# A change to a kernel

A Trainium2 kernel in Tile for eight cores. Each change is traced through the code before it is run; then its result is given, and at the end why.

## The inputs

From the reference program:

~~~python
D_MODEL = 1024
BATCH = 1
SEQ = 256
DEPTH = 1
MOBA_HEAD_DIM = 64
MOBA_HEADS = (D_MODEL // 2) // MOBA_HEAD_DIM
MOBA_WIDTH = MOBA_HEADS * MOBA_HEAD_DIM
MOBA_BLOCK = 256
MOBA_TOPK = 3
Q_BLOCK = 128
GLA_HEADS = 4
GLA_VAL_DIM = (D_MODEL // 2) // GLA_HEADS
GLA_KEY_DIM = GLA_VAL_DIM // 2
GLA_VWIDTH = GLA_HEADS * GLA_VAL_DIM
GLA_KWIDTH = GLA_HEADS * GLA_KEY_DIM
GLA_GATE_RANK = 16
GLA_GATE_TAU = 16.0
GLA_CHUNK = 64
MIX_WIDTH = MOBA_WIDTH + GLA_VWIDTH
IN_COLS = 3 * MOBA_WIDTH + 2 * GLA_KWIDTH + 2 * GLA_VWIDTH + GLA_GATE_RANK
D_FF = 256 * ((8 * D_MODEL // 3 + 255) // 256)
CONV_WIDTH = 3
ROPE_THETA = 10000.0
EPS = 1e-6
kernel_name = "hymba_moba_gla_convglu"
_drawn_inputs = setup_float32
def setup_float32(seed: int = 0) -> dict:
    key = jax.random.key(0)
    ks = jax.random.split(key, 16)
    f32 = jnp.float32
    D, L = D_MODEL, DEPTH
    nrm = lambda k, shape, fan: jax.random.normal(k, shape, f32) * (fan ** -0.5)
    return {
        "x": jax.random.normal(ks[0], (BATCH, SEQ, D), f32),
        "attn_norm_g": 1.0 + 0.02 * jax.random.normal(ks[1], (L, D), f32),
        "w_in": nrm(ks[2], (L, D, IN_COLS), D),
        "w_gate_up": nrm(ks[3], (L, GLA_GATE_RANK, GLA_KWIDTH), GLA_GATE_RANK),
        "b_gate": 0.1 * jax.random.normal(ks[4], (L, GLA_KWIDTH), f32),
        "gla_norm_g": 1.0 + 0.02 * jax.random.normal(ks[5], (L, GLA_HEADS, GLA_VAL_DIM), f32),
        "w_out": nrm(ks[6], (L, MIX_WIDTH, D), MIX_WIDTH),
        "ffn_norm_g": 1.0 + 0.02 * jax.random.normal(ks[7], (L, D), f32),
        "w_ffn_up": nrm(ks[8], (L, D, 2 * D_FF), D),
        "conv_w": nrm(ks[9], (L, CONV_WIDTH, 2 * D_FF), CONV_WIDTH),
        "conv_b": 0.02 * jax.random.normal(ks[10], (L, 2 * D_FF), f32),
        "w_ffn_down": nrm(ks[11], (L, D_FF, D), D_FF),
        "final_norm_g": 1.0 + 0.02 * jax.random.normal(ks[12], (D,), f32),
    }
def setup_float32(seed=0):
    import zlib
    import numpy as np
    out = dict(_drawn_inputs(seed))
    spreads = {}
    factors = {'attn_norm_g': 2.83,
     'b_gate': 3.184,
     'gla_norm_g': 6.462,
     'ffn_norm_g': 4.105,
     'conv_b': 4.192,
     'final_norm_g': 2.892}
    for name, (base, spread) in spreads.items():
        noise = np.random.default_rng([zlib.crc32(name.encode()), seed]).standard_normal(out[name].shape)
        drawn = base * np.exp(spread * noise) if base else spread * noise
        out[name] = __import__('jax').numpy.asarray(drawn.astype(out[name].dtype))
    for name, factor in factors.items():
        out[name] = (out[name] * factor).astype(out[name].dtype)
    return out
def setup_inputs():
    return {k: jnp.asarray(v).astype(jnp.bfloat16) for k, v in setup_float32(0).items()}
~~~

## The kernel

This version passes the check below.

~~~python
import contextlib
import numpy as np
import ml_dtypes
import concourse.bass as bass
from concourse import mybir
BF = mybir.dt.bfloat16
F32 = mybir.dt.float32
AF = mybir.ActivationFunctionType
OP = mybir.AluOpType
AX = mybir.AxisListType
RG = [list(range(8))]
S = 256
EPS = 1e-6
FT = [(0, 128), (128, 128), (256, 96)]
def input_shard_spec():
    ax = ("core_a", "core_b", "hbm")
    return {"w_out": (None, None, ax), "w_ffn_down": (None, ax, None)}
def _consts():
    bf = ml_dtypes.bfloat16
    p = np.arange(128)[:, None]
    n = np.arange(128)[None, :]
    dup = (p % 64 == n % 64).astype(np.float32)
    pos = np.arange(S, dtype=np.float64)[None, :]
    d = np.arange(128)[:, None] % 64
    inv = 1.0 / (10000.0 ** ((d % 32) / 32.0))
    ang = pos * inv
    cs = np.where(p < 64, np.cos(ang), np.where(d < 32, -np.sin(ang), np.sin(ang)))
    sel = [(4 * (p % 16) + q == np.arange(64)[None, :]).astype(np.float32) for q in range(4)]
    k = np.arange(64)
    blk = np.where(k[:, None] // 4 == k[None, :] // 4, 1.0 / 1024, 0.0).astype(np.float32)
    return (np.concatenate([dup, cs], 1).astype(bf),
            np.concatenate(sel, 1).astype(bf), blk)
def kernel(tc, ins, outs):
    nc = tc.nc
    dcs_np, sel_np, blk_np = _consts()
    dcs_d = nc.inline_tensor(dcs_np, name="c_dcs")
    sel_d = nc.inline_tensor(sel_np, name="c_sel")
    blk_d = nc.inline_tensor(blk_np, name="c_blk")
    pe, ve, ac, gp, sy = nc.tensor, nc.vector, nc.scalar, nc.gpsimd, nc.sync
    w_in = ins["w_in"][0].rearrange("(k p) c -> p k c", p=128)
    x_d = ins["x"][0]
    ET = mybir.EngineType
    with tc.sbuf_pool(name="sb", bufs=1) as P, tc.psum_pool(name="ps", bufs=1) as Q, \
            tc.manual_schedule(engines={ET.PE, ET.Activation, ET.DVE, ET.SP, ET.Pool}), contextlib.ExitStack() as stack:
        def sb(shape, dt, name):
            return P.tile(shape, dt, name=name)
        def ps(shape, dt, name, bank):
            return Q.tile(shape, dt, name=name, tag=f"b{bank}")
        xin = [sb([128, 1024], BF, f"x{i}") for i in range(2)]
        prm = sb([8, 128], BF, "prm")
        dcs = sb([128, 384], BF, "dcs")
        wA = sb([128, 8, 16], BF, "wA")
        wB = sb([128, 8, 2, 64], BF, "wB")
        wD = sb([128, 8, 2, 128], BF, "wD")
        wC = sb([128, 8, 4, 64], BF, "wC")
        gup = sb([17, 64], BF, "gup")
        gB = sb([128, 64], BF, "gB")
        sy.dma_start(out=xin[0][:], in_=x_d[0:128, :])
        pid = sy.partition_id()
        o64 = pid * 64
        hh = pid // 2
        oth = (hh * 4 + 1 - pid) * 64
        ac.dma_start(out=prm[:], in_=ins["attn_norm_g"][0].rearrange("(k p) -> k p", p=128))
        ac.dma_start(out=xin[1][:], in_=x_d[128:256, :])
        ac.preload_act_table_set("natural_log_exp_and_others")
        sy.dma_start(out=wA[:], in_=w_in[:, :, 3072:3088])
        sy.dma_start(out=wB[:, :, 0, :], in_=w_in[:, :, bass.ds(hh * 64 + 1536, 64)])
        sy.dma_start(out=wB[:, :, 1, :], in_=w_in[:, :, bass.ds(hh * 64 + 1792, 64)])
        sy.dma_start(out=gup[0:16, :], in_=ins["w_gate_up"][0][:, bass.ds(hh * 64, 64)])
        sy.dma_start(out=gup[16:17, :], in_=ins["b_gate"][:, bass.ds(hh * 64, 64)])
        sy.dma_start(out=wD[:, :, 1, 0:64], in_=w_in[:, :, bass.ds(o64 + 512, 64)])
        sy.dma_start(out=dcs[:], in_=dcs_d[:])
        sy.dma_start(out=wD[:, :, 0, 0:64], in_=w_in[:, :, bass.ds(o64, 64)])
        sy.dma_start(out=wC[:, :, 0, :], in_=w_in[:, :, bass.ds(o64 + 2560, 64)])
        sy.dma_start(out=wC[:, :, 1, :], in_=w_in[:, :, bass.ds(o64 + 2048, 64)])
        sy.dma_start(out=wC[:, :, 2, :], in_=w_in[:, :, bass.ds(oth + 2048, 64)])
        sy.dma_start(out=wC[:, :, 3, :], in_=w_in[:, :, bass.ds(o64 + 1024, 64)])
        gcol = sb([128, 1], BF, "gcol")
        sy.dma_start(out=gB[:], in_=ins["gla_norm_g"].rearrange("o h d -> o (h d)")[0, bass.ds(o64, 64)].partition_broadcast(128))
        wO = sb([128, 8, 128], BF, "wO")
        wo_d = ins["w_out"][0].rearrange("(s r q) d -> s q r d", s=2, q=64)
        for s in range(2):
            sy.dma_start(out=wO[s * 64:(s + 1) * 64], in_=wo_d[s])
        sy.dma_start(out=gcol[:], in_=ins["ffn_norm_g"].rearrange("o d -> d o")[bass.ds(pid * 128, 128), :])
        cvr = sb([8, 352], BF, "cvr")
        sy.dma_start(out=cvr[0:6, :], in_=ins["conv_w"][0].rearrange("j (h c) -> (j h) c", h=2)[:, bass.ds(pid * 352, 352)])
        sy.dma_start(out=cvr[6:8, :], in_=ins["conv_b"].rearrange("o (h c) -> (o h) c", h=2)[:, bass.ds(pid * 352, 352)])
        wU = [sb([128, 4, 2, 352], BF, f"wU{k}") for k in range(2)]
        wu_d = ins["w_ffn_up"][0].rearrange("(k p) (h c) -> p k h c", p=128, h=2)
        def load_up(k, h):
            sy.dma_start(out=wU[k][:, :, h, :], in_=wu_d[:, k * 4:k * 4 + 4, h, bass.ds(pid * 352, 352)])
        load_up(0, 0)
        load_up(0, 1)
        load_up(1, 0)
        load_up(1, 1)
        wF = sb([128, 3, 1024], BF, "wF")
        wf_d = ins["w_ffn_down"][0]
        sel = sb([128, 256], BF, "sel")
        blk = sb([64, 64], F32, "blk")
        fg = sb([64, 256], BF, "fg")
        dup, cs = dcs[:, 0:128], dcs[:, 128:384]
        one = sb([128, 128], BF, "one")
        ve.memset(one[:], 1.0)
        wrm = sb([128, 512], BF, "wrm")
        ve.memset(wrm[:], 0.0)
        eps = sb([128, 1], F32, "eps")
        ve.memset(eps[:], EPS)
        inv1k = sb([128, 1], BF, "inv1k")
        ve.memset(inv1k[:], 1.0 / 1024)
        lr = sb([17, 256], BF, "lr")
        ve.memset(lr[:], 1.0)
        c18 = sb([128, 192], BF, "c18")
        ve.memset(c18[:], 0.125)
        ident = sb([128, 128], BF, "ident")
        U = sb([128, 128], BF, "U")
        Bm = sb([128, 128], BF, "Bm")
        Dm = sb([128, 128], BF, "Dm")
        mneg = sb([128, 128], BF, "mneg")
        kh = sb([128, 4, 256], BF, "kh")
        msk = sb([128, 2, 192], BF, "msk")
        hs = [sb([128, 2, 258], BF, f"hs{t}") for t in range(3)]
        xz = [sb([128, 8, 16, 4], BF, f"xz{a}") for a in range(2)]
        xsl = sb([128, 2, 128], BF, "xsl")
        cR = sb([128, 256], F32, "cR")
        R = sb([128, 256], F32, "R")
        gp.affine_select(ident[:], one[:], [[1, 128]], OP.is_equal, 0.0, base=0, channel_multiplier=-1)
        gp.affine_select(U[:], one[:], [[1, 128]], OP.is_ge, 0.0, base=0, channel_multiplier=-1)
        gp.affine_select(Bm[:], one[:], [[32, 4], [0, 32]], OP.is_ge, 0.0, base=15, channel_multiplier=-1)
        gp.tensor_tensor(Dm[:], U[:], Bm[:], OP.subtract)
        gp.affine_select(mneg[:], wrm[:, 0:128], [[-1, 128]], OP.is_ge, 1e30, base=0, channel_multiplier=1)
        for h in range(4):
            ve.memset(kh[:, h], 0.0)
        gp.tensor_copy(wD[:, :, 1, 64:96], wD[:, :, 1, 32:64])
        gp.tensor_copy(wD[:, :, 1, 96:128], wD[:, :, 1, 0:32])
        gp.tensor_copy(wD[:, :, 0, 64:96], wD[:, :, 0, 32:64])
        gp.tensor_copy(wD[:, :, 0, 96:128], wD[:, :, 0, 0:32])
        for r in range(2):
            gp.affine_select(msk[:, r, 0:128], c18[:, 0:128], [[64, 4], [1, 32]], OP.is_ge, 0.0, base=32 * r,
                             channel_multiplier=-1)
            gp.affine_select(msk[:, r, 128:192], c18[:, 0:64], [[64, 2], [1, 32]], OP.is_ge, 0.0, base=32 * r,
                             channel_multiplier=-1)
        for t in range(3):
            gp.memset(hs[t][:, :, 0:2], 0.0)
        for a in range(2):
            gp.memset(xz[a][:], 0.0)
        def warm(n, bank):
            w = ps([128, 512], F32, f"wm{nc.next_id()}", bank)
            for _ in range(n):
                pe.matmul(w[:], lhsT=wrm[:, 0:128], rhs=wrm[:], start=True, stop=True)
        warm(4, 5)
        ss = sb([128, 2], F32, "ss")
        rs = sb([128, 2], F32, "rs")
        junk = sb([128, 1024], BF, "junk")
        xT = sb([128, 8, 256], BF, "xT")
        gat = sb([128, 8], F32, "gat")
        pg = ps([128, 8], BF, "pg", 7)
        pxT = [[ps([128, 4, 128], BF, f"pxT{i}{b}", ((0, 1), (3, 4))[i][b]) for b in range(2)] for i in range(2)]
        pxU = ps([128, 2, 128], BF, "pxU", 6)
        def tr(i, k):
            pe.transpose(pxU[:, k - 6, :] if i == 1 and k >= 6 else pxT[i][k // 4][:, k % 4, :], xin[i][:, k * 128:(k + 1) * 128], ident[:])
        def ev(i, b):
            ve.tensor_tensor(xT[:, 4 * b:4 * b + 4, i * 128:(i + 1) * 128], pxT[i][b][:],
                             gat[:, 4 * b:4 * b + 4].unsqueeze(2).to_broadcast([128, 4, 128]), OP.mult)
        pe.transpose(pg[:], prm[0:8, :], ident[0:8, 0:8])
        ve.tensor_copy(gat[:], pg[:])
        for i in range(2):
            for k in range(8):
                tr(i, k)
            ac.activation(junk[:], xin[i][:], AF.Square, accum_out=ss[:, i:i + 1])
        ev(0, 0)
        ev(0, 1)
        ev(1, 0)
        ve.tensor_tensor(xT[:, 4:6, 128:256], pxT[1][1][:, 0:2, :],
                         gat[:, 4:6].unsqueeze(2).to_broadcast([128, 2, 128]), OP.mult)
        def evk(k):
            ac.activation(xT[:, k, 128:256], pxU[:, k - 6, :], AF.Copy, scale=gat[:, k:k + 1])
        lms = sb([128, 2], F32, "lms")
        rs16 = sb([128, 2], BF, "rs16")
        nrs = sb([128, 2], F32, "nrs")
        ac.activation(lms[:], ss[:], AF.Ln, bias=eps[:], scale=1.0 / 1024)
        evk(6)
        ac.activation(rs16[:], lms[:], AF.Exp, scale=-0.5)
        evk(7)
        ac.activation(rs[:], lms[:], AF.Exp, scale=-0.5)
        R_p = ps([128, 256], F32, "R_p", 7)
        lz = ps([16, 256], F32, "lz", 2)
        def lzm(i, ks):
            for k in ks:
                pe.matmul(lz[:, i * 128:(i + 1) * 128], lhsT=wA[:, k, :], rhs=xT[:, k, i * 128:(i + 1) * 128],
                          start=(k == 0), stop=(k == 7))
        lzm(0, range(8))
        lzm(1, range(4))
        for i in range(2):
            pe.matmul(R_p[:, i * 128:(i + 1) * 128], lhsT=rs16[:, i:i + 1].to_broadcast([128, 128]), rhs=ident[:], start=True, stop=True)
        lzm(1, range(4, 8))
        ac.copy(R[:], R_p[:])
        ve.tensor_tensor(lr[0:16, :], lz[:], R[0:16, :], OP.mult)
        qk = [ps([128, 256], F32, f"qk{s}", (2, 4)[s]) for s in range(2)]
        def proj(s, ks):
            for k in ks:
                pe.matmul(qk[s][:], lhsT=wD[:, k, s, :], rhs=xT[:, k, :], start=(k == 0), stop=(k == 7))
        gqk = ps([128, 256], F32, "gqk", 3)
        def gproj(ks):
            for k in ks:
                pe.matmul(gqk[:], lhsT=wB[:, k].rearrange("p s c -> p (s c)"), rhs=xT[:, k, :], start=(k == 0), stop=(k == 7))
        za = sb([128, 2, 64], F32, "za")
        q2 = sb([128, 256], BF, "q2")
        k2 = sb([128, 256], BF, "k2")
        kr = sb([128, 256], BF, "kr")
        ls = sb([128, 2, 2, 64], BF, "ls")
        gqs = sb([128, 256], BF, "gqs")
        rf = sb([128, 4], F32, "rf")
        qx = sb([128, 256], BF, "qx")
        kx = sb([128, 4, 256], BF, "kx")
        qh = sb([128, 256], BF, "qh")
        mx = sb([128, 2], F32, "mx")
        sm = sb([128, 2], F32, "sm")
        pr = sb([128, 384], BF, "pr")
        vn = sb([128, 2, 192], BF, "vn")
        ex = sb([128, 2, 64], F32, "ex")
        gs = sb([128, 2, 64], F32, "gs")
        AT = sb([128, 6, 2, 32], BF, "AT")
        ATf = AT[:].rearrange("p j r t -> p (j r t)")
        osq = sb([128, 2, 128], BF, "osq")
        ors = sb([128, 2], F32, "ors")
        yn = sb([128, 2, 128], BF, "yn")
        yT = sb([128, 256], BF, "yT")
        pt = sb([128, 384], BF, "pt")
        hv = [slice(i * 128, (i + 1) * 128) for i in range(2)]
        Y = sb([128, 8, 256], BF, "Y")
        X1 = sb([128, 8, 256], BF, "X1")
        SSs = [sb([128, 8], F32, f"SS{i}") for i in range(2)]
        xr = sb([128, 8, 32], BF, "xr")
        drs = [sb([128, 1024], BF, f"drecv{a}") for a in range(2)]
        FGs = [sb([64, 8, 256], BF, f"FG{a}") for a in range(2)]
        cc = stack.enter_context(tc.collective(
            replica_groups=RG, shared_outs=[t[:] for t in (Y, X1, *SSs, xr, *drs, *FGs)], sems=16))
        gproj(range(5))
        zn = ps([128, 2, 64], F32, "zn", 7)
        for i in range(2):
            pe.matmul(zn[:, i, :], lhsT=lr[:, i * 128:(i + 1) * 128], rhs=gup[:], start=True, stop=True)
        gproj(range(5, 8))
        ve.tensor_tensor(cR[:], cs, R[:], OP.mult)
        ac.activation(za[:], zn[:], AF.Abs)
        ac.activation(za[:], za[:], AF.Exp, scale=-1.0)
        ac.activation(za[:], za[:], AF.Ln, bias=1.0)
        ve.tensor_tensor(gqs[:], gqk[:], R[:], OP.mult)
        ve.tensor_scalar(nrs[:], rs[:], -1.0, None, OP.mult)
        ve.tensor_scalar(lms[:], lms[:], -0.5, None, OP.mult)
        proj(1, range(5))
        gd = [ps([128, 256], F32, f"gd{s}", (0, 6)[s]) for s in range(2)]
        for s in (0, 1):
            hs_ = slice(64 * s, 64 * s + 64)
            pe.matmul(gd[s][:], lhsT=dup[hs_, :], rhs=gqs[hs_, :], start=True, stop=True)
        proj(1, range(5, 8))
        for i in range(2):
            ve.scalar_tensor_tensor(ls[:, i], zn[:, i].unsqueeze(1).to_broadcast([128, 2, 64]), 0.0,
                                    za[:, i].unsqueeze(1).to_broadcast([128, 2, 64]), OP.min, OP.subtract)
        ve.tensor_tensor(k2[:], qk[1][:], cR[:], OP.mult)
        G = ps([128, 2, 256], F32, "G", 1)
        l0, l1 = [ls[:, i].rearrange("p c d -> p (c d)") for i in range(2)]
        pe.matmul(G[:, 0, 0:128], lhsT=l0, rhs=U[:], start=True, stop=True)
        pe.matmul(G[:, 0, 128:256], lhsT=l0, rhs=one[:], start=True, stop=False)
        pe.matmul(G[:, 0, 128:256], lhsT=l1, rhs=U[:], start=False, stop=True)
        pe.matmul(G[:, 1, 0:128], lhsT=l0, rhs=Dm[:], start=True, stop=True)
        pe.matmul(G[:, 1, 128:256], lhsT=l1, rhs=Dm[:], start=True, stop=True)
        proj(0, range(4))
        kd = ps([128, 256], F32, "kd", 5)
        pe.matmul(kd[:], lhsT=dup, rhs=k2[:], start=True, stop=True)
        proj(0, range(4, 8))
        G4 = G[:, 0].rearrange("p (j r t) -> p j r t", j=4, r=2)
        for r in range(2):
            lo = slice(64 * r, 64 * r + 64)
            ac.activation(rf[lo, :], G4[lo, :, r, 15], AF.Copy, scale=1.0 / 16)
        ac.activation(qx[:], G[:, 1], AF.Exp, scale=1.0 / 16)
        def kexp(j):
            n = 64 * (j + 1)
            ac.activation(kx[:, j, 0:n], G[:, 0, 0:n], AF.Exp, bias=rf[:, j:j + 1], scale=-1.0 / 16)
        def khat(j):
            n = 64 * (j + 1)
            ve.tensor_tensor(kh[:, j, 0:n], gd[1][:, 0:n], kx[:, j, 0:n], OP.mult)
        sc = [ps([128, 128 * (i + 1)], F32, f"sc{i}", (4, 2)[i]) for i in range(2)]
        def smax(i):
            ve.tensor_reduce(mx[:, i:i + 1], sc[i][:], AX.X, OP.min)
        def sexp(i):
            ac.activation(pr[:, 128 * i:128 * (2 * i + 1)], sc[i][:], AF.Exp, bias=mx[:, i:i + 1], scale=-1.0,
                          accum_out=sm[:, i:i + 1])
        vr_p = [ps([128, 256], F32, f"vr_p{i}", (7, 0)[i]) for i in range(2)]
        def vproj(i, ks=range(8)):
            for k in ks:
                pe.matmul(vr_p[i][:], lhsT=xT[:, k, i * 128:(i + 1) * 128],
                          rhs=wC[:, k].rearrange("p s c -> p (s c)"), start=(k == 0), stop=(k == 7))
        pA = [ps([128, 192], F32, f"pA{r}", (3, 5)[r]) for r in range(2)]
        def gscore(jc):
            for j, c in jc:
                for r in range(2):
                    lo = slice(64 * r, 64 * r + 64)
                    b = 2 * j + r
                    pe.matmul(pA[r][:, c * 32:(c + 1) * 32], lhsT=kh[lo, j, 128 * (c // 4):128 * (c // 4) + 128],
                              rhs=qh[lo, b * 32:(b + 1) * 32], start=True, stop=True)
        def amask(c0, c1):
            for r in range(2):
                ve.tensor_tensor(AT[:, c0:c1, r, :], pA[r][:, c0 * 32:c1 * 32].rearrange("p (j t) -> p j t", t=32),
                                 msk[:, r, c0 * 32:c1 * 32].rearrange("p (j t) -> p j t", t=32), OP.mult)
        def gateexp(i):
            ac.activation(ex[:, i], vr_p[i][:, 0:64], AF.Exp, scale=nrs[:, i:i + 1])
        def gates(i):
            ve.tensor_tensor(gs[:, i], vr_p[i][:, 0:64], gB[:], OP.mult)
        def vals(i):
            ac.activation(vn[:, i], vr_p[i][:, 64:256], AF.Copy, scale=rs[:, i:i + 1])
        def gmul(i):
            gp.tensor_tensor(gs[:, i], gs[:, i], ex[:, i], OP.mult)
        oy = [ps([128, (192, 128)[i]], F32, f"oy{i}", (1, 7)[i]) for i in range(2)]
        def osquare(i):
            ac.activation(osq[:, i], oy[i][:, 0:128], AF.Square, accum_out=ors[:, i:i + 1])
        def ors_ln(i):
            ac.activation(ors[:, i:i + 1], ors[:, i:i + 1], AF.Ln, bias=eps[:], scale=1.0 / 128)
        def ors_exp(i):
            ac.activation(ors[:, i:i + 1], ors[:, i:i + 1], AF.Exp, bias=lms[:, i:i + 1], scale=-0.5)
        def gatelog(i):
            ac.activation(ex[:, i], ex[:, i], AF.Ln, bias=1.0)
        def gatesig(i):
            ac.activation(ex[:, i], ex[:, i], AF.Exp, scale=-1.0)
        def ynat(i):
            ve.scalar_tensor_tensor(yn[:, i, 64:128], oy[i][:, 0:64], ors[:, i:i + 1], gs[:, i], OP.mult, OP.mult)
        def ymoba(i):
            ve.tensor_scalar(yn[:, i, 0:64], oy[i][:, 128:192], sm[:, i:i + 1], None, OP.mult)
        kexp(0)
        kexp(1)
        ac.copy(kr[:], kd[:])
        ve.tensor_tensor(qh[:], gd[0][:], qx[:], OP.mult)
        khat(0)
        khat(1)
        ve.scalar_tensor_tensor(q2[:], qk[0][:], -0.125, cR[:], OP.mult, OP.mult)
        kexp(2)
        kexp(3)
        khat(2)
        vproj(0, range(4))
        gscore(((0, 0), (1, 1)))
        vproj(0, range(4, 8))
        amask(0, 2)
        khat(3)
        pe.matmul(sc[0][:], lhsT=ident[:], rhs=mneg[:], start=True, stop=False)
        pe.matmul(sc[0][:], lhsT=q2[:, 0:128], rhs=kr[:, 0:128], start=False, stop=True)
        pe.matmul(sc[1][:, 128:256], lhsT=ident[:], rhs=mneg[:], start=True, stop=False)
        pe.matmul(sc[1][:, 128:256], lhsT=q2[:, 128:256], rhs=kr[:, 128:256], start=False, stop=True)
        pe.matmul(sc[1][:, 0:128], lhsT=q2[:, 128:256], rhs=kr[:, 0:128], start=True, stop=True)
        gscore(((2, 2), (2, 4), (3, 3), (3, 5)))
        vals(0)
        gateexp(0)
        smax(0)
        smax(1)
        sexp(0)
        gatelog(0)
        vproj(1, range(2))
        pe.matmul(oy[0][:, 0:128], lhsT=ATf[:, 0:128], rhs=vn[:, 0, 0:128], start=True, stop=True)
        vproj(1, range(2, 4))
        pt_p = ps([128, 128], BF, "pt_p", 6)
        pt_q = ps([128, 256], BF, "pt_q", 4)
        pe.transpose(pt_p[:], pr[:, 0:128], ident[:])
        vproj(1, range(4, 8))
        osquare(0)
        amask(2, 6)
        gates(0)
        ve.tensor_copy(pt[:, 0:128], pt_p[:])
        ve.reciprocal(sm[:, 0:1], sm[:, 0:1])
        ors_ln(0)
        gatesig(0)
        ors_exp(0)
        ve.tensor_tensor(gs[:, 0], gs[:, 0], ex[:, 0], OP.mult)
        ac.activation(vn[:, 1, 0:128], vr_p[1][:, 64:192], AF.Copy, scale=rs[:, 1:2])
        sexp(1)
        gateexp(1)
        pe.matmul(oy[0][:, 128:192], lhsT=pt[:, 0:128], rhs=vn[:, 0, 128:192], start=True, stop=True)
        ymoba(0)
        ynat(0)
        ve.tensor_scalar(vn[:, 1, 128:192], vr_p[1][:, 192:256], rs[:, 1:2], None, OP.mult)
        pe.matmul(oy[1][:], lhsT=ATf[:, 128:256], rhs=vn[:, 0, 0:128], start=True, stop=False)
        pe.matmul(oy[1][:], lhsT=ATf[:, 256:384], rhs=vn[:, 1, 0:128], start=False, stop=True)
        yTp = ps([128, 256], BF, "yTp", 6)
        x1p = [ps([128, 128], F32, f"x1p{i}", (5, 3)[i]) for i in range(2)]
        gpid = gp.partition_id()
        for i in range(2):
            gp.tensor_copy(xsl[:, i, :], xin[i][:, bass.ds(gpid * 128, 128)])
        pe.transpose(yTp[:, hv[0]], yn[:, 0], ident[:])
        for b in (1, 2):
            pe.transpose(pt_q[:, (b - 1) * 128:b * 128], pr[:, b * 128:(b + 1) * 128], ident[:])
        ve.tensor_copy(yT[:, hv[0]], yTp[:, hv[0]])
        gates(1)
        ve.tensor_copy(pt[:, 128:384], pt_q[:])
        osquare(1)
        gatelog(1)
        ors_ln(1)
        gatesig(1)
        ors_exp(1)
        warm(1, 2)
        om1 = ps([128, 64], F32, "om1", 0)
        pe.matmul(om1[:], lhsT=pt[:, 128:256], rhs=vn[:, 0, 128:192], start=True, stop=False)
        pe.matmul(om1[:], lhsT=pt[:, 256:384], rhs=vn[:, 1, 128:192], start=False, stop=True)
        ve.reciprocal(sm[:, 1:2], sm[:, 1:2])
        ve.tensor_tensor(gs[:, 1], gs[:, 1], ex[:, 1], OP.mult)
        ac.activation(yn[:, 1, 0:64], om1[:], AF.Copy, scale=sm[:, 1:2])
        ynat(1)
        warm(2, 2)
        for i in range(2):
            pe.matmul(x1p[i][:], lhsT=xsl[:, i, :], rhs=ident[:], start=True, stop=False)
        pe.transpose(yTp[:, hv[1]], yn[:, 1], ident[:])
        ve.tensor_copy(yT[:, hv[1]], yTp[:, hv[1]])
        ac.preload_act_table_set("abs_reciprocal_sqrt_and_small")
        gcf = sb([128, 1], F32, "gcf")
        def send(i, out, in_, **kw):
            n = cc.remote_dma_broadcast_einops(out, in_, remote_sem=cc.sems[i], **kw)
            cc.wait_inc(cc.sems[i], n, acquire=[out])
        for i in range(2):
            send((0, 9)[i], Y[:, :, hv[i]], yT[:, hv[i]], repeat="R p f -> S p R f")
        ve.tensor_copy(gcf[:], gcol[:])
        x1g = sb([128, 256], BF, "x1g")
        sqs = sb([128, 256], BF, "sqs")
        x1o = sb([128, 256], BF, "x1o")
        ssp = ps([128, 2], F32, "ssp", 4)
        sso = [sb([128, 1], F32, f"sso{i}") for i in range(2)]
        def rowsq(i):
            pe.matmul(ssp[:, i:i + 1], lhsT=sqs[:, hv[i]], rhs=inv1k[:], start=True, stop=True)
            ve.tensor_copy(sso[i][:], ssp[:, i:i + 1])
        def outproj(i):
            for r in range(8):
                pe.matmul(x1p[i][:], lhsT=wO[:, r, :], rhs=Y[:, r, hv[i]], start=False, stop=(r == 7))
        def x1out(i):
            for b in range(2 - i):
                n = 128 // (2 - i)
                ve.tensor_scalar(x1g[:, i * 128 + b * n:i * 128 + (b + 1) * n], x1p[i][:, b * n:(b + 1) * n], gcf[:], None, OP.mult)
            ac.activation(sqs[:, hv[i]], x1p[i][:], AF.Square)
        outproj(0)
        x1out(0)
        cvT = sb([128, 3, 8], F32, "cvT")
        cvp = ps([128, 3, 8], BF, "cvp", 7)
        for t, (c0, cn) in enumerate(FT):
            pe.transpose(cvp[0:cn, t, :], cvr[:, c0:c0 + cn], ident[0:8, 0:8])
        ve.tensor_copy(cvT[:, 0:2, :], cvp[:, 0:2, :])
        ve.tensor_copy(cvT[0:96, 2, :], cvp[0:96, 2, :])
        def cv(t, j, h):
            cn = FT[t][1]
            return cvT[0:cn, t, j * 2 + h:j * 2 + h + 1]
        dg = [None] + [sb([FT[t][1], 2, 3, FT[t][1]], BF, f"dg{t}") for t in (1, 2)]
        def diag(t, j):
            cn = FT[t][1]
            ve.tensor_scalar(dg[t][:, 0, j, :], ident[0:cn, 0:cn], cv(t, j, 0), None, OP.mult)
        for j in range(3):
            diag(1, j)
        warm(2, 0)
        outproj(1)
        rowsq(0)
        x1out(1)
        for i in range(2):
            ac.copy(x1o[:, hv[i]], x1p[i][:])
        for i, sl in ((1, slice(0, 64)), (10, slice(64, 128)), (3, None), (2, hv[1])):
            if sl is None:
                send(i, SSs[0][:].unsqueeze(2), sso[0][:], repeat="R p f -> S p R f")
            else:
                send(i, X1[:, :, sl], x1g[:, sl], repeat="R p f -> S p R f")
        hT = [sb([128, 256], BF, f"hT{t}") for t in range(3)]
        hps = [[ps([128, 2, 128], F32, f"hp{t}{b}", (t, 6 - t)[b]) for b in range(2)] for t in range(2)]
        hp2 = [ps([128, 256], F32, f"hp2{h}", (2, 0)[h]) for h in range(2)]
        def hreg(t, h, lo, n):
            cn = FT[t][1]
            return hp2[h][0:cn, lo:lo + n] if t == 2 else hps[t][lo // 128][:, h, lo % 128:lo % 128 + n]
        def up(t, lo, n, hs_=(0, 1), ks=range(8)):
            c0, cn = FT[t]
            for h in hs_:
                for k in ks:
                    pe.matmul(hreg(t, h, lo, n), lhsT=wU[k // 4][:, k % 4, h, c0:c0 + cn], rhs=X1[:, k, lo:lo + n],
                              start=(k == 0), stop=(k == 7))
        up(0, 0, 64)
        up(0, 64, 64)
        tot = [sb([128, 1], F32, f"tot{i}") for i in range(2)]
        def rsum(i):
            ve.tensor_reduce(tot[i][:], SSs[i][:], AX.X, OP.add)
        rsum(0)
        rowsq(1)
        send(12, SSs[1][:].unsqueeze(2), sso[1][:], repeat="R p f -> S p R f")
        send(4, xr[:], x1o[:], rearrange="R d (S t) -> S d R t", sizes=dict(t=32))
        for a in range(2):
            for q in range(4):
                gp.tensor_copy(xz[a][:, 2 * q:2 * q + 2, :, q], xr[:, 2 * q:2 * q + 2, 16 * a:16 * a + 16])
        ve.memset(wF[0:1, :, 0:1], 0.0)
        for h in range(2):
            for j in range(3):
                ve.tensor_scalar(dg[2][:, h, j, :], ident[0:96, 0:96], cv(2, j, h), None, OP.mult)
        for t, (c0, cn) in enumerate(FT):
            sy.dma_start(out=wF[0:cn, t, :], in_=wf_d[c0:c0 + cn, :])
        sy.dma_start(out=sel[:], in_=sel_d[:])
        sy.dma_start(out=blk[:], in_=blk_d[:])
        sy.dma_start(out=fg[:], in_=ins["final_norm_g"].rearrange("(q j) -> q j", q=4).partition_broadcast(16))
        tot16 = [sb([128, 1], BF, f"tot16{i}") for i in range(2)]
        rbp = ps([128, 256], F32, "rbp", 7)
        rb = sb([128, 256], F32, "rb")
        def rstd(i):
            ac.activation(tot16[i][:], tot[i][:], AF.Abs_reciprocal_sqrt, bias=eps[:])
        def rbc(i):
            pe.matmul(rbp[:, hv[i]], lhsT=tot16[i][:].to_broadcast([128, 128]), rhs=ident[:], start=True, stop=True)
            ve.tensor_copy(rb[:, hv[i]], rbp[:, hv[i]])
        def scale(t, hs_, lo, n):
            cn = FT[t][1]
            if t == 2:
                ve.tensor_tensor(hs[t][0:cn, hs_, 2:258], hreg(t, hs_, 0, 256), rb[0:cn, :], OP.mult)
                return
            ve.tensor_tensor(hs[t][0:cn, hs_, 2 + lo:2 + lo + n], hreg(t, hs_, lo, n),
                             rb[0:cn, lo:lo + n].unsqueeze(1).to_broadcast([cn, 2, n]), OP.mult)
        gts = [sb([128, 256], BF, f"gt{t}") for t in range(3)]
        def silu(t, g, vbias):
            cn = FT[t][1]
            ac.activation(gts[t][0:cn, :], g, AF.Silu, bias=cv(t, 3, 0) if vbias else 0.0)
        def gate(t, v):
            cn = FT[t][1]
            v4, g4 = [y.rearrange("p (s a t) -> p s a t", a=2, t=16) for y in (v, gts[t][0:cn, :])]
            o4 = hT[t][0:cn, :].rearrange("p (a s t) -> p s a t", a=2, t=16)
            if t < 2:
                ve.tensor_tensor(o4, v4, g4, OP.mult)
            else:
                for a in range(2):
                    ve.scalar_tensor_tensor(o4[:, :, a, :], v4[:, :, a, :], cv(t, 3, 1), g4[:, :, a, :], OP.add, OP.mult)
        both = slice(0, 2)
        rstd(0)
        up(1, 0, 128, (0,))
        up(1, 0, 128, (1,), range(6))
        rbc(0)
        up(1, 0, 128, (1,), range(6, 8))
        rsum(1)
        rstd(1)
        scale(0, both, 0, 128)
        ac.preload_act_table_set("silu_and_others")
        up(0, 128, 128, (0,))
        up(0, 128, 128, (1,))
        scale(1, both, 0, 128)
        rbc(1)
        scale(0, both, 128, 128)
        up(1, 128, 128)
        up(2, 0, 256)
        cg = sb([128, 256], BF, "cg")
        cw = [sb([128, 3, 256], BF, f"cw{t}") for t in range(2)]
        def taps(t, js=(2, 1, 0)):
            for j in js:
                if j == 2:
                    ac.activation(cw[t][:, j, :], hs[t][:, 1, j:j + 256], AF.Identity, bias=cv(t, 3, 1), scale=cv(t, j, 1))
                else:
                    ac.activation(cw[t][:, j, :], hs[t][:, 1, j:j + 256], AF.Copy, scale=cv(t, j, 1))
        def tapsum(t, js=(1, 0)):
            for j in js:
                ve.tensor_tensor(cw[t][:, 2, :], cw[t][:, 2, :], cw[t][:, j, :], OP.add)
        ve.tensor_scalar(cg[:], hs[0][:, 0, 2:258], cv(0, 2, 0), cv(0, 3, 0), OP.mult, OP.add)
        ve.scalar_tensor_tensor(cg[:], hs[0][:, 0, 1:257], cv(0, 1, 0), cg[:], OP.mult, OP.add)
        scale(1, both, 128, 128)
        ve.scalar_tensor_tensor(cg[:], hs[0][:, 0, 0:256], cv(0, 0, 0), cg[:], OP.mult, OP.add)
        taps(0)
        taps(1, (2,))
        silu(0, cg[:], False)
        taps(1, (1, 0))
        tapsum(0, (1,))
        scale(2, 0, 0, 256)
        tapsum(0, (0,))
        gate(0, cw[0][:, 2, :])
        scale(2, 1, 0, 256)
        hc1 = ps([128, 256], F32, "hc1", 7)
        hc2 = [ps([96, 256], F32, f"hc2{h}", 1 + h) for h in range(2)]
        def conv_pe(t, hs_):
            for h in hs_:
                for j in range(3):
                    pe.matmul((hc1 if t == 1 else hc2[h])[:], lhsT=dg[t][:, h, j, :], rhs=hs[t][0:FT[t][1], h, j:j + 256], start=(j == 0), stop=(j == 2))
        dps = [[ps([128, 512], F32, f"dp{a}{h}", ((3, 4), (5, 6))[a][h]) for h in range(2)] for a in range(2)]
        def down(t, a, hs_=(0, 1)):
            cn = FT[t][1]
            for h in hs_:
                pe.matmul(dps[a][h][:], lhsT=hT[t][0:cn, a * 128:(a + 1) * 128], rhs=wF[0:cn, t, h * 512:(h + 1) * 512],
                          start=(t == 0), stop=(t == 2))
        conv_pe(1, (0,))
        conv_pe(2, (0,))
        down(0, 0)
        conv_pe(2, (1,))
        down(0, 1)
        tapsum(1)
        silu(1, hc1[:], True)
        gate(1, cw[1][:, 2, :])
        silu(2, hc2[0][:], True)
        ac.preload_act_table_set("abs_reciprocal_sqrt_and_small")
        gate(2, hc2[1][:])
        for t, a, h in ((1, 0, 0), (1, 0, 1), (2, 0, 0), (2, 0, 1), (1, 1, 0), (2, 1, 0), (1, 1, 1), (2, 1, 1)):
            down(t, a, (h,))
        fin = [ps([64, 256], F32, f"fin{a}", 1 + a) for a in range(2)]
        def resid(a, rs_):
            for r in rs_:
                pe.matmul(fin[a][:, (r % 2) * 128:(r % 2) * 128 + 128], lhsT=xz[a][:, r].rearrange("p t q -> p (t q)"),
                          rhs=ident[:], start=(r == 0), stop=False)
        resid(0, range(8))
        od = outs[0][0].rearrange("(s a t) (q j) -> a (t q) s j", s=8, a=2, q=4)
        for a in range(2):
            ds_ = sb([128, 1024], BF, f"dsend{a}")
            ve.tensor_copy(ds_[:, 0:512], dps[a][0][:])
            ac.copy(ds_[:, 512:1024], dps[a][1][:])
            for h in (slice(0, 512), slice(512, 1024)):
                send(((5, 14), (6, 13))[a][h.start // 512], drs[a][:, h], ds_[:, h], rearrange="R (S t) d -> S (R t) d", sizes=dict(t=16))
        fs = [sb([64, 1], F32, f"fs{a}") for a in range(2)]
        fr = [sb([64, 1], F32, f"fr{a}") for a in range(2)]
        ft = [ps([64, 1], F32, f"ft{a}", (7, 0)[a]) for a in range(2)]
        fj = [sb([64, 256], BF, f"fj{a}") for a in range(2)]
        fo = [sb([64, 256], BF, f"fo{a}") for a in range(2)]
        fw = [sb([64, 256], BF, f"fw{a}") for a in range(2)]
        def fsum(a, qs):
            for q in qs:
                pe.matmul(fin[a][:], lhsT=sel[:, q * 64:(q + 1) * 64], rhs=drs[a][:, q * 256:(q + 1) * 256], start=False, stop=(q == 3))
        def fsq(a):
            ac.activation(fj[a][:], fin[a][:], AF.Square, accum_out=fs[a][:])
        def fmean(a):
            pe.matmul(ft[a][:], lhsT=blk[:], rhs=fs[a][:], start=True, stop=True)
        def frstd(a):
            ac.activation(fr[a][:], ft[a][:], AF.Abs_reciprocal_sqrt, bias=eps[0:64])
        fsum(0, range(2))
        resid(1, range(2))
        fsum(0, range(2, 4))
        fsq(0)
        ve.tensor_tensor(fw[0][:], fin[0][:], fg[:], OP.mult)
        resid(1, range(2, 8))
        fsum(1, range(2))
        fmean(0)
        fsum(1, range(2, 4))
        frstd(0)
        ve.tensor_scalar(fo[0][:], fw[0][:], fr[0][:], None, OP.mult)
        fsq(1)
        ve.tensor_tensor(fw[1][:], fin[1][:], fg[:], OP.mult)
        fmean(1)
        frstd(1)
        ve.tensor_scalar(fo[1][:], fw[1][:], fr[1][:], None, OP.mult)
        for a, i, p0, p1, q in ((0, 7, 0, 32, sy), (0, 15, 32, 64, ac), (1, 8, 0, 32, sy), (1, 11, 32, 64, ac)):
            send(i, FGs[a][p0:p1], fo[a][p0:p1], repeat="R p f -> S p R f")
            q.dma_start(out=od[a, p0:p1], in_=FGs[a][p0:p1])
~~~

## The check

Each version is built for the chip and then run in the instruction-level simulator with its race detector on. The run must end, and the outputs must be finite and agree with the reference within bounds. A version can fail by a data race, a semaphore race, a deadlock, NaN or inf, wrong values, a read of memory that it has not written, or a refusal by the build. The simulator fills memory that was never written with NaN and refuses most reads of bytes that still belong to an earlier tile. Tile gives a tile its slot at its first write; tiles of one tag take their slots in the order in which the code first writes them, while other ready work may be reordered; a deadlock over slots is found when the kernel is built. The race detector takes semaphore waits and drains, with what follows from them, as order. Queue order serves between TensorE's matmuls and transposes, except in the row-tile case below; on another engine it does not order a compute instruction's write after an earlier compute instruction's read, whatever the distance. It also counts as data races, when nothing orders them, two engines on one PSUM bank and 32-partition quadrant, reads included; two matmuls from different row tiles of one tiling mode into one bank and quadrant; and two Pool instructions in which different Q7 cores both read or both write the same 16 partitions, the cores being counted from each operand's start partition. A wait on an engine's compute instruction covers its earlier compute instructions. Most reads of SBUF or PSUM bytes last written under another tensor's name are refused, padding included.

## Change 1, to the kernel above

~~~diff
--- before.py
+++ after.py
@@ -234,7 +234,7 @@
         drs = [sb([128, 1024], BF, f"drecv{a}") for a in range(2)]
         FGs = [sb([64, 8, 256], BF, f"FG{a}") for a in range(2)]
         cc = stack.enter_context(tc.collective(
-            replica_groups=RG, shared_outs=[t[:] for t in (Y, X1, *SSs, xr, *drs, *FGs)], sems=16))
+            replica_groups=RG, shared_outs=[t[:] for t in (Y, X1, *SSs, xr, *drs, *FGs)], sems=18))
         gproj(range(5))
         zn = ps([128, 2, 64], F32, "zn", 7)
         for i in range(2):
@@ -374,21 +374,22 @@
         pe.matmul(oy[0][:, 128:192], lhsT=pt[:, 0:128], rhs=vn[:, 0, 128:192], start=True, stop=True)
         ymoba(0)
         ynat(0)
-        ve.tensor_scalar(vn[:, 1, 128:192], vr_p[1][:, 192:256], rs[:, 1:2], None, OP.mult)
         pe.matmul(oy[1][:], lhsT=ATf[:, 128:256], rhs=vn[:, 0, 0:128], start=True, stop=False)
         pe.matmul(oy[1][:], lhsT=ATf[:, 256:384], rhs=vn[:, 1, 0:128], start=False, stop=True)
         yTp = ps([128, 256], BF, "yTp", 6)
-        x1p = [ps([128, 128], F32, f"x1p{i}", (5, 3)[i]) for i in range(2)]
+        qv = [slice(q * 64, (q + 1) * 64) for q in range(4)]
+        x1p = [ps([128, 64], F32, f"x1p{q}", (5, 1, 3, 0)[q]) for q in range(4)]
         gpid = gp.partition_id()
         for i in range(2):
             gp.tensor_copy(xsl[:, i, :], xin[i][:, bass.ds(gpid * 128, 128)])
         pe.transpose(yTp[:, hv[0]], yn[:, 0], ident[:])
         for b in (1, 2):
             pe.transpose(pt_q[:, (b - 1) * 128:b * 128], pr[:, b * 128:(b + 1) * 128], ident[:])
+        osquare(1)
         ve.tensor_copy(yT[:, hv[0]], yTp[:, hv[0]])
         gates(1)
         ve.tensor_copy(pt[:, 128:384], pt_q[:])
-        osquare(1)
+        ve.tensor_scalar(vn[:, 1, 128:192], vr_p[1][:, 192:256], rs[:, 1:2], None, OP.mult)
         gatelog(1)
         ors_ln(1)
         gatesig(1)
@@ -402,8 +403,8 @@
         ac.activation(yn[:, 1, 0:64], om1[:], AF.Copy, scale=sm[:, 1:2])
         ynat(1)
         warm(2, 2)
-        for i in range(2):
-            pe.matmul(x1p[i][:], lhsT=xsl[:, i, :], rhs=ident[:], start=True, stop=False)
+        for q in range(4):
+            pe.matmul(x1p[q][:], lhsT=xsl[:, q // 2, :], rhs=ident[:, qv[q % 2]], start=True, stop=False)
         pe.transpose(yTp[:, hv[1]], yn[:, 1], ident[:])
         ve.tensor_copy(yT[:, hv[1]], yTp[:, hv[1]])
         ac.preload_act_table_set("abs_reciprocal_sqrt_and_small")
@@ -411,8 +412,8 @@
         def send(i, out, in_, **kw):
             n = cc.remote_dma_broadcast_einops(out, in_, remote_sem=cc.sems[i], **kw)
             cc.wait_inc(cc.sems[i], n, acquire=[out])
-        for i in range(2):
-            send((0, 9)[i], Y[:, :, hv[i]], yT[:, hv[i]], repeat="R p f -> S p R f")
+        for q in range(4):
+            send((0, 9, 16, 17)[q], Y[:, :, qv[q]], yT[:, qv[q]], repeat="R p f -> S p R f")
         ve.tensor_copy(gcf[:], gcol[:])
         x1g = sb([128, 256], BF, "x1g")
         sqs = sb([128, 256], BF, "sqs")
@@ -422,16 +423,17 @@
         def rowsq(i):
             pe.matmul(ssp[:, i:i + 1], lhsT=sqs[:, hv[i]], rhs=inv1k[:], start=True, stop=True)
             ve.tensor_copy(sso[i][:], ssp[:, i:i + 1])
-        def outproj(i):
+        def outproj(q):
             for r in range(8):
-                pe.matmul(x1p[i][:], lhsT=wO[:, r, :], rhs=Y[:, r, hv[i]], start=False, stop=(r == 7))
-        def x1out(i):
-            for b in range(2 - i):
-                n = 128 // (2 - i)
-                ve.tensor_scalar(x1g[:, i * 128 + b * n:i * 128 + (b + 1) * n], x1p[i][:, b * n:(b + 1) * n], gcf[:], None, OP.mult)
-            ac.activation(sqs[:, hv[i]], x1p[i][:], AF.Square)
-        outproj(0)
-        x1out(0)
+                pe.matmul(x1p[q][:], lhsT=wO[:, r, :], rhs=Y[:, r, qv[q]], start=False, stop=(r == 7))
+        def x1out(q):
+            ve.tensor_scalar(x1g[:, qv[q]], x1p[q][:], gcf[:], None, OP.mult)
+            ac.activation(sqs[:, qv[q]], x1p[q][:], AF.Square)
+        def x1own(q):
+            ac.copy(x1o[:, qv[q]], x1p[q][:])
+        for q in range(2):
+            outproj(q)
+            x1out(q)
         cvT = sb([128, 3, 8], F32, "cvT")
         cvp = ps([128, 3, 8], BF, "cvp", 7)
         for t, (c0, cn) in enumerate(FT):
@@ -448,11 +450,15 @@
         for j in range(3):
             diag(1, j)
         warm(2, 0)
-        outproj(1)
+        outproj(2)
+        x1out(2)
+        x1own(0)
+        x1own(1)
+        outproj(3)
         rowsq(0)
-        x1out(1)
-        for i in range(2):
-            ac.copy(x1o[:, hv[i]], x1p[i][:])
+        x1out(3)
+        x1own(2)
+        x1own(3)
         for i, sl in ((1, slice(0, 64)), (10, slice(64, 128)), (3, None), (2, hv[1])):
             if sl is None:
                 send(i, SSs[0][:].unsqueeze(2), sso[0][:], repeat="R p f -> S p R f")
~~~

### Trace

**Step 1. The hunks.**
- `sems=16` becomes `sems=18`, so `cc.sems` gains indices 16 and 17.
- The VectorE scaling of `vn[:, 1, 128:192]` from `vr_p[1]` (tag b0) moves from after `ynat(0)` to after the `pt_q` copy.
- `x1p` changes from two `[128, 128]` tiles on tags b5, b3 to four `[128, 64]` tiles on tags b5, b1, b3, b0; `qv` holds four 64-column slices.
- `osquare(1)` moves ahead on ScalarE, before the `yT`, `gates(1)` and `pt` lines.
- The opening matmuls of `x1p` become four, with `rhs=ident[:, qv[q % 2]]`.
- The `Y` sends become four, on semaphores 0, 9, 16, 17.
- `outproj`, `x1out` and the new `x1own` work per quarter. `outproj(2)` and `outproj(3)` stand after `warm(2, 0)`, which is an unchanged line.

**Step 2. Semaphores.** Are indices 16 and 17 used by another send? The later lists are (1, 10, 3, 2), 12, 4, (5, 14), (6, 13) and 7, 15, 8, 11. Together with 0 and 9 they cover 0 to 15 once each, so 16 and 17 are fresh. The total of 18 is small beside the 256 hardware semaphores of a NeuronCore that the Trainium skill gives in its overview. Any limit inside `tc.collective` is not printed.

**Step 3. The moved `vn` write.** Who reads `vn[:, 1, 128:192]`? Only the second `om1` matmul, `rhs=vn[:, 1, 128:192]`, later in the code than the new place. The `oy[1]` matmuls read `vn[:, 1, 0:128]`, written by ScalarE. The source `vr_p[1]` holds tag b0 until its last reader. `om1` is on tag b0 as well, and its first write comes after the moved line in code. `om1` therefore waits for `gates(1)`, `gateexp(1)`, the ScalarE copy into `vn[:, 1, 0:128]` and this read; none of those depends on `om1`. The DVE order is `gates(1)`, the `pt` copy, the `vn` scaling, `reciprocal`; the `pt` copy needs only the `pt_q` transposes, which precede `om1` on TensorE. That part can proceed.

**Step 4. `osquare(1)` earlier.** It reads `oy[1]`, complete after two TensorE matmuls that precede the transposes. Those need `AT`, `vn[:, 0]` and `vn[:, 1, 0:128]`, all issued before. ScalarE does not hold up anything that `oy[1]` needs, and `ors_ln(1)` still follows it.

**Step 5. Shapes of the quarter matmuls.** For q=0: `lhsT=xsl[:, 0, :]`, `rhs=ident[:, 0:64]`, output `[128, 64]`, giving columns 0 to 63 of the transposed slice. For q=3: `xsl[:, 1, :]` with `ident[:, 64:128]`, tokens 192 to 255. `outproj(q)` accumulates `Y[:, r, qv[q]]` onto the same 64 columns. Values agree: `x1g`, `sqs` and `x1o` are filled at `qv[q]`, four quarters making 256 columns. Each accumulation group sits in its own bank, so no `first_mm` clears another group's bits.

**Step 6. Slots of b5, b1 and b3.** Tag b5 last held `pA[1]`, whose reads are in `amask`; b3 held `pA[0]`, likewise. Tag b1 held `oy[0]`, whose readers are `osquare(0)`, `ymoba(0)` and `ynat(0)`. All of those are issued before the opening matmuls and wait for nothing later. The next tenants are `hps[1][0]` on b1, `hps[1][1]` on b5 and `dps[0][0]` on b3, all first written after the `x1own` copies. These three tags have a clean handover.

**Step 7. Slot of b0.** The writing order on this tag is: `vr_p[1]`, `om1`, `x1p[3]`, the tile made by `warm(2, 0)`, then `hps[0][0]`. `om1` is read by the ScalarE copy into `yn[:, 1, 0:64]`, before the opening matmuls, so `x1p[3]` can take the slot at `pe.matmul(x1p[q][:], lhsT=xsl[:, q // 2, :], ..., start=True, stop=False)` with q=3.

How long does `x1p[3]` keep it? Its later accessors are the eight matmuls of `outproj(3)`, the two reads in `x1out(3)` and the copy in `x1own(3)`. Its release depends on all of them.

**Step 8. What stands between.** Is there a first write on b0 before those accessors? The code order on TensorE is: opening matmuls q=0..3, transpose of `yn[:, 1]`, `outproj(0)`, `outproj(1)`, three `cvr` transposes, `warm(2, 0)`, `outproj(2)`, `outproj(3)`. The function does `w = ps([128, 512], F32, ..., bank)`, with `tag=f"b{bank}"`, so the tag is b0. The pool has `bufs=1`: one slot for b0, and `x1p[3]` owns it.

The first matmul of `warm(2, 0)` must therefore wait for the release of `x1p[3]`. That release needs `outproj(3)`, which stands behind the warm matmul on the same engine.

**Step 9. Could the warm matmul be moved behind `outproj(3)`?** The context is `tc.manual_schedule(engines={ET.PE, ...})`, which names TensorE, so its written order holds. Tiles of one tag are first written in code order, and `x1p[3]` was already written, so the warm tile cannot come before it either. Reordering among other work cannot help TensorE pass a blocked instruction in its own fixed stream. In the earlier version `x1p` used b5 and b3 only, so the b0 owner before `warm(2, 0)` was `om1`, finished by then; the new index `(5, 1, 3, 0)[3]` makes the conflict.

**Step 10. The other lines.** `cvp` on b7 follows `oy[1]`, whose last read is `ynat(1)`; `ssp` on b4 follows `pt_q`. `rowsq(0)` reads `sqs[:, 0:128]`, filled by `x1out(0)` and `x1out(1)`. `Y` quarters are disjoint and each matmul reads only its quarter. `x1own(0)` and `x1own(1)` read b5 and b1, and `outproj(3)` writes b0. No further fault appears.

**Step 11. Weighing.** One fault is found, and it holds on every schedule: the warm tile waits on b0 for `x1p[3]`, while `outproj(3)` waits behind the warm matmul. It is a cycle over a slot, met at build time, before any simulated run. The forecast is a deadlock.

Verdict before the run: it deadlocks (chance of passing: 3 in 100).

### Result

The version deadlocked.

~~~text
concourse.bass_interp.DeadlockException: Deadlock detected!
Tile wm532_533 (needed by I-534, InstMatmult from kernel.py::149) is waiting for a slot of tag 'b0' of pool 'ps' (bufs=1); all of that tag's slots are held by x1p3_446.
If the tiles on a line above must be live at the same time, raise bufs= for their tag or give some of them another tag.
Core 0, ins I-535, InstMatmult from kernel.py::149 deadlocked waiting for instruction I-534, InstMatmult from kernel.py::149 to start in instruction I-535
Core 0, ins I-536, InstMatmult from kernel.py::428 deadlocked waiting for instruction I-535, InstMatmult from kernel.py::149 to start in instruction I-536
Core 0, ins I-537, InstMatmult from kernel.py::428 deadlocked waiting for instruction I-536, InstMatmult from kernel.py::428 to start in instruction I-537
Core 0, ins I-538, InstMatmult from kernel.py::428 deadlocked waiting for instruction I-537, InstMatmult from kernel.py::428 to start in instruction I-538
Core 0, ins I-544, InstTensorScalarPtr from kernel.py::430 deadlocked waiting for instruction I-543, InstMatmult from kernels/ti
~~~

## Trying a fix

Steps 7 to 9 found this fault: wm532_533, written by I-534 from `warm(2, 0)`, waits on b0 for x1p3_446, whose `outproj(3)` matmuls stand behind it. The warm-up needs an idle bank; b2 is dead between `warm(2, 2)` and `hp2[0]`, so the four quarters keep their banks.

~~~diff
--- before.py
+++ after.py
@@ -450,5 +450,5 @@
         for j in range(3):
             diag(1, j)
-        warm(2, 0)
+        warm(2, 2)
         outproj(2)
         x1out(2)
~~~

On b2 the previous owner is the tile of the earlier `warm(2, 2)`, which has no later accessor, and `hp2[0]` follows only after `up(1, 128, 128)`. On b0 `hps[0][0]` then follows `x1p[3]`, whose last read, `x1own(3)`, waits for nothing after it. A second fault could still hide in the two added `Y` semaphores or in the moved `vn` write, since the build stopped early; neither shows one in the code. Chance of passing: 90 in 100.

The patched version passed the check.

The pass confirms that moving the scratch tile to b2 removes the deadlock, and it accepts `sems=18`, the moved `vn` write, the earlier `osquare(1)` and the quarter sends together; no run tested those hunks singly, and the patched version was not run on a chip. The patch cures the fault for the check, adds no order and keeps the whole change. The printed code shows no other place with the same slip.

## Why change 1 failed

The deciding rule is that a tile holds its slot until its last accessor is done, and `bufs=1` in the code gives `ps` one slot for each tag. With TensorE's written order fixed by `manual_schedule`, a new tenant whose first write stands on TensorE ahead of the old tenant's remaining matmuls can never start. Before the change `x1p` lay on b5 and b3, and `om1`, the tenant of b0 before `warm(2, 0)`, needed no later TensorE instruction for its release.

On a chip. The build stops while the instructions are being ordered, so no program exists and nothing reaches a chip.

The trace in hindsight. The forecast was right. Step 8 decided it, with step 7 naming the holder. Step 9 rested partly on the unprinted builder behaviour behind `manual_schedule`; the chain of waits in the message supports it. Step 2 left any limit inside `tc.collective` open; the patched version keeps `sems=18` and passes, so 18 is accepted. In that version the moved `vn` write, the earlier `osquare(1)` and the quarter sends pass the check together. Step 1 is inexact where it says that `osquare(1)` moves ahead on ScalarE: the three lines it passes are all VectorE instructions, so its place in the code moves and the order of the ScalarE instructions stays as it was. The trace named no second fault, and the run showed none.

To carry over. When a tile that stays open across code moves to another tag of a pool with `bufs=1`, list every first write on that tag between the tile's first and last access, including scratch tiles made by unchanged helper calls such as `warm`.
